# A change to a kernel

A Trainium2 kernel in raw Bass. Each change is traced through the code before it is run; then its result is given, and at the end why.

## The inputs

From the reference program:

~~~python
D_MODEL = 1024
BATCH = 1
SEQ = 256
DEPTH = 1
D_RNN = 1024
RNN_BLOCKS = 16
RNN_BW = D_RNN // RNN_BLOCKS
CONV_W = 4
LRU_C = 8.0
N_HEADS = 8
HEAD_DIM = 128
D_ATT = N_HEADS * HEAD_DIM
KV_RANK = 256
IDX_HEADS = 8
IDX_DIM = 64
TOPK_MAX = 256
Q_BLOCK = 128
N_BUCKETS = 32
MAX_DIST = 128
N_EXPERTS = 16
N_GROUPS = 4
EXPERTS_PER_GROUP = N_EXPERTS // N_GROUPS
TOP_K_EXPERTS = 2
D_EXPERT = 512
ALPHA = (2 * DEPTH) ** 0.25
BETA = (8 * DEPTH) ** -0.25
LN_EPS = 1e-5
RMS_EPS = 1e-6
SPLITS = (D_RNN, D_RNN, D_ATT, KV_RANK, IDX_HEADS * IDX_DIM, IDX_DIM, IDX_HEADS, D_MODEL, D_MODEL)
D_IN = sum(SPLITS)
SPLIT_AT = tuple(int(v) for v in np.cumsum(SPLITS)[:-1])
kernel_name = "hybrid_rglru_dsa_groupmoe_deepnorm"
_drawn_inputs = setup_inputs
def setup_inputs(seed: int = 0) -> dict:
    key = jax.random.key(seed)
    ks = jax.random.split(key, 24)
    f32 = jnp.float32
    L = DEPTH
    def nrm(k, shape, scale):
        return jax.random.normal(k, shape, f32) * scale
    u = jax.random.uniform(ks[9], (L, D_RNN), f32, 0.9, 0.999)
    a0 = u ** (1.0 / LRU_C)
    lru_lambda = jnp.log(a0) - jnp.log1p(-a0)
    return {
        "x": nrm(ks[0], (BATCH, SEQ, D_MODEL), 1.0),
        "w_in": nrm(ks[1], (L, D_MODEL, D_IN), D_MODEL ** -0.5),
        "conv_w": nrm(ks[2], (L, CONV_W, D_RNN), CONV_W ** -0.5),
        "conv_b": nrm(ks[3], (L, D_RNN), 0.01),
        "lru_wa": nrm(ks[4], (L, RNN_BLOCKS, RNN_BW, RNN_BW), RNN_BW ** -0.5),
        "lru_ba": nrm(ks[5], (L, D_RNN), 0.01),
        "lru_wx": nrm(ks[6], (L, RNN_BLOCKS, RNN_BW, RNN_BW), RNN_BW ** -0.5),
        "lru_bx": nrm(ks[7], (L, D_RNN), 0.01),
        "lru_lambda": lru_lambda,
        "kv_norm": 1.0 + nrm(ks[8], (L, KV_RANK), 0.02),
        "w_uk": nrm(ks[10], (L, N_HEADS, KV_RANK, HEAD_DIM), KV_RANK ** -0.5),
        "w_uv": nrm(ks[11], (L, N_HEADS, KV_RANK, HEAD_DIM), KV_RANK ** -0.5),
        "proj_rnn": nrm(ks[12], (L, D_RNN, D_MODEL), D_RNN ** -0.5),
        "proj_att": nrm(ks[13], (L, D_ATT, D_MODEL), D_ATT ** -0.5),
        "w_out": nrm(ks[14], (L, D_MODEL, D_MODEL), BETA * D_MODEL ** -0.5),
        "ln1_g": 1.0 + nrm(ks[15], (L, D_MODEL), 0.02),
        "ln1_b": nrm(ks[16], (L, D_MODEL), 0.01),
        "w_router": nrm(ks[17], (D_MODEL, N_EXPERTS), D_MODEL ** -0.5),
        "router_bias": nrm(ks[18], (N_EXPERTS,), 0.01),
        "exp_w_gate": nrm(ks[19], (L, N_EXPERTS, D_MODEL, D_EXPERT), D_MODEL ** -0.5),
        "exp_w_up": nrm(ks[20], (L, N_EXPERTS, D_MODEL, D_EXPERT), D_MODEL ** -0.5),
        "exp_w_down": nrm(ks[21], (L, N_EXPERTS, D_EXPERT, D_MODEL), BETA * D_EXPERT ** -0.5),
        "ln2_g": 1.0 + nrm(ks[22], (L, D_MODEL), 0.02),
        "ln2_b": nrm(ks[23], (L, D_MODEL), 0.01),
        "rel_bias": nrm(jax.random.fold_in(key, 99), (N_BUCKETS, N_HEADS), 0.1),
    }
def setup_inputs(seed=0):
    import zlib
    import numpy as np
    out = dict(_drawn_inputs(seed))
    spreads = {}
    factors = {'conv_b': 11.475,
     'lru_ba': 192.604,
     'lru_bx': 64.0,
     'kv_norm': 8.0,
     'ln2_g': 22.71,
     'ln2_b': 46.606,
     'rel_bias': 4.384,
     'ln1_b': 3.211}
    for name, (base, spread) in spreads.items():
        noise = np.random.default_rng([zlib.crc32(name.encode()), seed]).standard_normal(out[name].shape)
        drawn = base * np.exp(spread * noise) if base else spread * noise
        out[name] = __import__('jax').numpy.asarray(drawn.astype(out[name].dtype))
    for name, factor in factors.items():
        out[name] = (out[name] * factor).astype(out[name].dtype)
    return out
~~~

## The kernel

This version passes the check below. Parts that the changes do not touch are left out, as marked.

~~~python
from contextlib import ExitStack
import numpy as np
import concourse.bass as bass
from concourse import mybir
F32 = mybir.dt.float32
F32R = mybir.dt.float32r
I32 = mybir.dt.int32
U32 = mybir.dt.uint32
ALU = mybir.AluOpType
ACT = mybir.ActivationFunctionType
AX = mybir.AxisListType
P = 128
D = 1024
S = 256
KC = D // P
TT = S // P
# ... lines 17 to 38 left out
SUBS = 4
# ... lines 40 to 43 left out
U0, G1, D0, U1, G0_NEXT, D1, U0_NEXT = 1, 2, 3, 4, 5, 6, 7
# ... lines 45 to 51 left out
RING = 8
SPREAD_BANKS = (7, 2, 3, 4)
BANKS = 4
def mixer_pieces():
# ... lines 56 to 63 left out
    out += [("pa", c) for c in range(KC)] + [("wo", c) for c in range(KC)]
# ... lines 65 to 68 left out
def mixer_jobs():
# ... lines 70 to 76 left out
    return out + [("pa", c) for c in range(KC)]
JOBS = mixer_jobs()
JOB_AT = {key: j for j, key in enumerate(JOBS)}
SCORE_HEADS = [(0, 2, 4, 6), (1, 3, 5, 7), (0, 2), (1, 3), (4, 6), (5, 7)]
EARLY = (8, 11, 14, 17)
BY_DVE = {"ckv", "q", "v", "pr", "pa"}
def emptied_count(j):
    mine = JOBS[j][0] in BY_DVE
    return mine, sum((k in BY_DVE) == mine for k, _ in JOBS[:j + 1])
def jobs_to_free(i):
    kind, c = PIECES[i]
    last = {"ckv": ("ckv", 1), "uk": ("k", 4 * c + 3), "uv": ("v", 3)}.get(kind, (kind, c))
    return JOB_AT[last] + 1
def hybrid_layer(nc, x, xT, wp, w_widx, conv_w, conv_b, lru_w, lru_ba, lru_bx, lam, kvn, ln1_g, ln1_b,
                 w_router, router_bias, w_gate, w_up, w_down, ln2_g, ln2_b, rel_bias, bucket_hot, out):
    with ExitStack() as ctx:
# ... lines 93 to 96 left out
        def sem(name):
            return ctx.enter_context(nc.semaphore(name))
# ... lines 99 to 112 left out
        x1 = split(page(A_), a=TT)
        conv = split(page(B_), a=KC)
        kT = split(page(B_), a=HEADS)
        acc = split(page(B_), a=TT)
# ... lines 117 to 125 left out
        lnv = split(page(T_), a=2)
# ... lines 127 to 135 left out
        ring = sb("ring", [P, RING, 1024])
# ... lines 137 to 154 left out
        ln2v = split(xrnn_flat, a=2)
# ... lines 156 to 158 left out
        before = sb("before", [P, P])
# ... lines 160 to 175 left out
        ckvT = sb("ckvT", [P, CC, S])
        wid = sb("wid", [P, TT, IDX_HEADS])
        stat = sb("stat", [P, 16])
        sc = sb("sc", [P, 3 * P])
        work = sb("work", [P, 3 * P])
        top = sb("top", [P, 8])
        bm = sb("bm", [P, 2, 3 * P])
        lg_at = next_address()
        lg = sb("lg", [P, 2, 3 * P])
        heS = nc.alloc_sbuf_tensor_at("heS", [P, FC, 2, SLOTS], F32R, offset=lg_at)
        moe_bm = bm[:, :, :].rearrange("p a b -> p (a b)")
        hot = split(moe_bm[:, 0:256], a=TT)
        hotc = split(moe_bm[:, 256:512], a=TT)
        spread = split(moe_bm[:, 512:768], a=TT)
        pT = sb("pT", [P, 3 * P])
        bhot = pT[0:BUCKETS, :]
        hst = sb("hst", [P, 2, 8])
        stats = sb("stats", [P, TT, 2, 6])
        mv = sb("mv", [P, TT, 4])
        rt = sb("rt", [P, TT, 96])
        cnt = sb("cnt", [P, 4])
        cnt_i = sb("cnt_i", [P, 4], I32)
        tmpm = lg[:, 0, 0:S]
        ps = [ctx.enter_context(nc.psum_tensor(f"ps{i}", [P, 512], F32)) for i in range(8)]
        s_small = sem("small_loaded")
# ... lines 201 to 206 stand in the diff
        s_bput = sem("bias_stored")
        s_toep = sem("toeplitz_loaded")
        s_tfp = sem("toeplitz_in_psum")
        s_tf = sem("toeplitz_ready")
        s_ln1 = sem("ln1_vectors")
        s_ln2 = sem("ln2_vectors")
        s_const = sem("constants")
        s_job = sem("job_done")
        s_actE = sem("emptied_by_act")
        s_dveE = sem("emptied_by_dve")
        s_sq = sem("ckv_squares")
        s_ms = sem("ckv_mean_squares")
        s_rms = sem("ckv_root")
        s_ckv = sem("ckv_ready")
        s_ckvTp = sem("ckvT_in_psum")
        s_ckvT = sem("ckvT_ready")
        s_scp = sem("scores_in_psum")
        s_relu = sem("relu_done")
        s_racc = sem("relu_used")
        s_bvp = sem("bias_in_psum")
        s_spe = sem("exp_lambda")
        s_sp = sem("softplus_ready")
        s_conv = sem("conv_ready")
        s_at = sem("decay_ready")
        s_sqa = sem("sqrt_arg")
# ... lines 232 to 247 left out
        s_x1 = sem("x1_ready")
# ... lines 249 to 274 left out
        s_htl = sem("hiddenT_lo_ready")
        s_ye = sem("y_half_copied")
        s_ys = sem("y_ready")
        s_gp = sem("spread_in_psum")
        s_g = sem("spread_ready")
        s_sp4 = sem("spread_out_in_psum")
        s_start = sem("accumulator_started")
        s_ac = sem("accumulated")
        s_fin = sem("result_ready")
        s_out = sem("result_stored")
        s_v = sem("vector_chain")
        s_a = sem("scalar_chain")
        s_p = sem("pool_chain")
        SMALL = 14
        block = ctx.enter_context(nc.Block())
        def piece(i):
            return ring[:, i % RING, :]
        def expert_ap(u, p, e):
            src = (w_gate, w_up, w_down)[u]
            return src[bass.ds(p * 2 + e, 1), :, :].rearrange("o p a -> (o p) a")
        @block.sync
        def _(sp_e):
            sp_e.dma_start(xT_sb, xT).then_inc(s_xT, 16)
            def ring_load(n):
                i, m = LOADS[n]
                if i >= RING:
# ... lines 301 to 307 stand in the diff
                sp_e.dma_start(dst, src).then_inc(s_small, 16)
            for n in (1, 2, 3):
                ring_load(n)
            sp_e.wait_ge(s_lruz, 1)
            for par in range(2):
                for m in range(2):
                    sp_e.dma_start(lruw[64 * par:64 * par + 64, :, m, 64 * par:64 * par + 64],
                                   lru_w[par, m].rearrange("i c j -> i c j")).then_inc(s_lruw, 16)
            for n in range(4, len(LOADS)):
                ring_load(n)
                if n == 6:
                    sp_e.wait_ge(s_bvec, 1)
                    sp_e.dma_start(scratch, bvec[:, :]).then_inc(s_bput, 16)
                if n in EARLY:
                    e, u = divmod(EARLY.index(n), 3)
                    sp_e.dma_start(ew[e][u][:, :], expert_ap(u, 0, e)).then_inc(s_wl[e][u], 16)
                if LOADS[n][0] <= PIECE_AT[("gr", 2)] < LOADS[n][0] + 2:
                    sp_e.wait_ge(s_conv, KC)
                    sp_e.wait_ge(s_bput, 16)
                    sp_e.dma_start(toep_rev, bass.AP(tensor=scratch.tensor, offset=scratch.offset,
                                                     ap=[[1, P], [3 * P, HEADS], [1, S]])).then_inc(s_toep, 16)
                if LOADS[n][0] <= PIECE_AT[("wo", 0)] < LOADS[n][0] + 2:
                    sp_e.wait_ge(s_job, JOB_AT[("q", HEADS - 1)] + 1)
                    sp_e.dma_start(x_sb, x.rearrange("(t p) d -> p t d", p=P)).then_inc(s_x, 16)
                    sp_e.wait_ge(s_bm, HEADS)
                    sp_e.dma_start(lnv[:, 0, :], ln1_g.partition_broadcast(P)).then_inc(s_ln1, 16)
                    sp_e.dma_start(lnv[:, 1, :], ln1_b.partition_broadcast(P)).then_inc(s_ln1, 16)
            sp_e.wait_ge(s_dveE, emptied_count(JOB_AT[("pa", KC - 1)])[1])
            sp_e.dma_start(ew[1][1][:, :], expert_ap(1, 0, 1)).then_inc(s_wl[1][1], 16)
            sp_e.wait_ge(s_wo, 2 * TT)
            sp_e.dma_start(ew[1][2][:, :], expert_ap(2, 0, 1)).then_inc(s_wl[1][2], 16)
            sp_e.dma_start(ln2v[:, 0, :], ln2_g.partition_broadcast(P)).then_inc(s_ln2, 16)
            sp_e.dma_start(ln2v[:, 1, :], ln2_b.partition_broadcast(P)).then_inc(s_ln2, 16)
            def load_pair(n, p, g0, d1=D1):
                for e, u, place in ((0, 0, g0), (0, 1, U0), (1, 0, G1), (0, 2, D0), (1, 1, U1), (1, 2, d1)):
                    sp_e.wait_ge(s_sub, n * (SUBS * PER_PAIR) + (SUBS * (place + 1) + DEPTH))
                    sp_e.dma_start(ew[e][u][:, :], expert_ap(u, p, e)).then_inc(s_wl[e][u], 16)
            def load_round(b):
                load_pair(PAIRS * b, 1, 0)
                with sp_e.Fori(1, PAIRS - 1) as p:
                    load_pair(p + PAIRS * b, p + 1, -1)
            load_round(0)
            sp_e.wait_ge(s_cnt, 1)
            def further(b):
                with sp_e.If(sp_e.value_load(cnt_i[0:1, b:b + 1], min_val=0, max_val=1)):
                    load_pair(PAIRS * b - 1, 0, -1, D1 - 1)
                    load_round(b)
# ... lines 355 to 365 stand in the diff
            pool.memset(ident[:, :], 0.0).then_inc(s_p, 1)
            pool.memset(flip[:, :], 0.0).then_inc(s_p, 1)
            pool.memset(before[:, :], 1.0).then_inc(s_p, 1)
            pool.memset(causal[:, :], 0.0).then_inc(s_p, 1)
            pool.memset(ones[:, :], 1.0).then_inc(s_const, 1)
            pool.wait_ge(s_p, 4)
            pool.affine_select(out=flip[:, :], in_=flip[:, :], compare_op=ALU.not_equal, fill=1.0, base=1 - P,
                               pattern=[[1, P]], channel_multiplier=1).then_inc(s_const, 1)
            pool.affine_select(out=ident[:, :], in_=ident[:, :], compare_op=ALU.not_equal, fill=1.0, base=0,
                               pattern=[[-1, P]], channel_multiplier=1).then_inc(s_const, 1)
            pool.affine_select(out=before[:, :], in_=before[:, :], compare_op=ALU.is_gt, fill=0.0, base=0,
                               pattern=[[1, P]], channel_multiplier=-1).then_inc(s_const, 1)
            pool.affine_select(out=causal[:, :], in_=causal[:, :], compare_op=ALU.is_ge, fill=FILL, base=P,
                               pattern=[[-1, S]], channel_multiplier=1).then_inc(s_const, 1)
            pool.iota(slot_no[:, :], pattern=[[1, ROUNDS * SLOTS]], base=0, channel_multiplier=0,
                      allow_small_or_imprecise_dtypes=True).then_inc(s_const, 1)
            pool.wait_ge(s_mask, 1)
            pool.wait_ge(s_tf, 4)
            for h in range(HEADS):
                if h >= 2:
                    pool.wait_ge(s_bmu, h - 1)
                pool.tensor_tensor(bm[:, h % 2, 0:P], toep[:, h, P:S], work[:, 0:P], ALU.add)
                pool.tensor_tensor(bm[:, h % 2, P:3 * P], toep[:, h, :], work[:, P:3 * P], ALU.add).then_inc(s_bm, 1)
            def low(n, e, u, place):
                for r in POOL_PARTS[u == 2]:
                    pool.wait_ge(s_hi, n * (SUBS * PER_PAIR) + (SUBS * place + r + 1))
                    pool.tensor_tensor(lo[e][u][:, r * SUB:(r + 1) * SUB], ew[e][u][:, r * SUB:(r + 1) * SUB],
                                       whi[:, place % 2 * SUBS + r, :].bitcast(F32), ALU.subtract).then_inc(s_lop, 1)
            def pair(n, last=False):
# ... lines 395 to 398 left out
                if not last:
                    low(n, 0, 0, G0_NEXT)
                low(n, 1, 2, D1 - 1 if last else D1)
# ... lines 402 to 416 left out
        def _(act):
# ... lines 418 to 425 left out
            def job(kind, c):
                j = JOB_AT[(kind, c)]
                act.wait_ge(s_job, j + 1)
                return ps[j % BANKS]
# ... lines 430 to 500 left out
            def high(n, e, u, place, parts=range(SUBS)):
                act.wait_ge(s_wl[e][u], (n + 1 if place in (G0_NEXT, U0_NEXT) and e == 0 and u < 2 else n) * 16 + 16)
                for r in parts:
                    act.wait_ge(s_sub, n * (SUBS * PER_PAIR) + (SUBS * place + r + 1))
                    act.activation(whi[:, place % 2 * SUBS + r, :], ew[e][u][:, r * SUB:(r + 1) * SUB], ACT.Copy).then_inc(s_hi, 1)
# ... lines 506 to 523 left out
                act.wait_ge(s_gs, n * 2 + (e + 2))
                act.activation(gsb, gsb, ACT.Silu).then_inc(s_si, 1)
            def hidden_T(n, e):
                act.wait_ge(s_htp, n * 2 + (e + 2))
                act.activation(heS[:, :, 0, :], ps[2][:, 0:FC * SLOTS].rearrange("p (a b) -> p a b", a=FC),
                               ACT.Copy).then_inc(s_ht, 1)
            def y_half(n, e, place):
                product_done(n, place)
                act.wait_ge(s_sp4, n * 4 + 1)
                for f in range(2):
                    act.activation(ysb[64 * e:64 * e + 64, f * 512:(f + 1) * 512],
                                   ps[5 + f][64 - 64 * e:128 - 64 * e, :], ACT.Copy).then_inc(s_ye, 1)
            def pair(n, par, first=False, last=False):
                if not first:
                    y_half(n - 1, 1, D1)
                silu(n, 0)
                high(n, 1, 0, G1)
                up_half(n, 0, U0)
                high(n, 0, 2, D0)
                gate_half(n, 1, G1)
                high(n, 1, 1, U1, (0, 1))
                hidden_T(n, 0)
                if not last:
                    gathered(n + 1, 0, 1 - par)
                    gathered(n + 1, 1, 1 - par)
                high(n, 1, 1, U1, (2, 3))
# ... lines 550 to 557 stand in the diff
                    high(n, 1, 2, D1)
                hidden_T(n, 1)
                if last:
                    y_half(n, 1, D1 - 1)
                else:
                    gate_half(n, 0, G0_NEXT)
                    high(n, 0, 1, U0_NEXT)
            def all_pairs(b):
                n = PAIRS * b
                if b:
                    high(n, 0, 0, 0)
                    high(n, 0, 1, U0)
                gathered(n, 0, 0)
                gathered(n, 1, 0)
                gate_half(n, 0, 0)
                pair(n, 0, first=True)
                with act.Fori(1, PAIRS - 1, 2) as p:
                    pair(p + n, 1)
                    pair(p + (n + 1), 0)
                pair(n + PAIRS - 1, 1, last=True)
            def deviation(t):
                act.wait_ge(s_var, t + 1)
                act.activation(mv[:, t, 2:3], mv[:, t, 2:3], ACT.Sqrt).then_inc(s_std, 1)
            def x1_T(t):
                for k in range(2):
                    act.wait_ge(s_x1Tp, 2 * t + k + 1)
                    act.activation(x1T[:, 4 * k:4 * k + 4, t * P:(t + 1) * P],
                                   ps[4 + k][:, :].rearrange("p (a b) -> p a b", a=4), ACT.Copy).then_inc(s_x1T, 1)
            deviation(0)
            x1_T(0)
            act.wait_ge(s_wo, 2 * TT)
            high(0, 0, 0, 0, (0, 1))
            deviation(1)
            high(0, 0, 0, 0, (2, 3))
            x1_T(1)
            for t in range(TT):
                act.wait_ge(s_rl, t + 1)
                act.activation(rt[:, t, 0:EXPERTS], ps[6 + t][:, 0:EXPERTS], ACT.Sigmoid).then_inc(s_aff, 1)
            high(0, 0, 1, U0)
            act.activation(stat[:, 8:9], ones[:, 0:1], ACT.Silu)
            for t in range(TT):
                act.activation(acc[:, t, :], x1[:, t, :], ACT.Copy, scale=ALPHA).then_inc(s_start, 1)
            all_pairs(0)
            def further(b):
                with act.If(act.value_load(cnt_i[0:1, b:b + 1], min_val=0, max_val=1)):
                    all_pairs(b)
                    if b + 1 < ROUNDS:
                        further(b + 1)
            further(1)
            for t in range(TT):
                act.wait_ge(s_var, TT + t + 1)
                act.activation(mv[:, t, 2:3], mv[:, t, 2:3], ACT.Sqrt).then_inc(s_std, 1)
        @block.tensor
        def _(pe):
# ... lines 612 to 618 stand in the diff
                if j >= BANKS:
                    by_dve, n = emptied_count(j - BANKS)
                    pe.wait_ge(s_dveE if by_dve else s_actE, n)
                return ps[j % BANKS]
            for free, count in ((s_htp, 1), (s_sp4, 1), (s_sub, DEPTH)):
                pe.sem_inc(free, count)
            def stay_awake(bank, count):
                for i in range(count):
                    pe.matmul(ps[bank][:, 0:P], ident[:, :], ident[:, :], start=(i == 0), stop=(i == count - 1))
            pe.wait_ge(s_const, 6)
            stay_awake(7, 9)
            pe.wait_ge(s_xT, 16)
            for c in range(CC):
                w = need("ckv", c).rearrange("p (k n) -> p k n", k=KC)
                for t in range(TT):
                    for k in range(KC):
                        ins = pe.matmul(ps[t][:, c * P:(c + 1) * P], xT_sb[:, k, t * P:(t + 1) * P], w[:, k, :],
                                        start=(k == 0), stop=(k == KC - 1))
            pe.wait_ge(s_small, 11 * 16)
            for t in range(TT):
                for k in range(KC):
                    ins = pe.matmul(ps[t][:, RANK:RANK + IDX_HEADS], xT_sb[:, k, t * P:(t + 1) * P], widx_w[:, k, :],
                                    start=(k == 0), stop=(k == KC - 1))
                ins.then_inc(s_job, 1)
            def plain(kind, c, rhs, wait=None):
                w = need(kind, c)
# ... lines 645 to 696 left out
            for h in range(HEADS):
                w = need("uk", h // 4).rearrange("p (h c d) -> p h c d", h=4, c=CC)
# ... lines 699 to 702 left out
            wv = [need("uv", c) for c in range(CC)]
# ... lines 704 to 712 left out
            def logits(h):
                pe.wait_ge(s_dveE, emptied_count(JOB_AT[("q", h)])[1])
                pe.wait_ge(s_actE, emptied_count(JOB_AT[("k", h)])[1])
# ... lines 716 to 719 left out
                pe.matmul(o[:, P:3 * P], q_sb[:, h, P:S], kT[:, h, :], start=True, stop=True).then_inc(s_lp, 1)
            def probs_T(h):
                pe.wait_ge(s_pn, h + 1)
                if h >= 1:
                    pe.wait_ge(s_pt, h)
                for i in range(3):
                    ins = pe.transpose(ps[6][:, i * P:(i + 1) * P], lg[:, h % 2, i * P:(i + 1) * P], ident[:, :])
                ins.then_inc(s_ptp, 1)
            def values(h):
                pe.wait_ge(s_pt, h + 1)
                if h >= 1:
                    pe.wait_ge(s_o, h)
                pe.matmul(ps[7][:, 0:S], v_sb[:, 0, h * HD:(h + 1) * HD], pT[:, 0:S], start=True, stop=False)
                pe.matmul(ps[7][:, P:S], v_sb[:, 1, h * HD:(h + 1) * HD], pT[:, S:3 * P], start=False,
                          stop=True).then_inc(s_op, 1)
            for h in range(HEADS + 1):
                if h < HEADS:
                    logits(h)
                if h + 2 < HEADS:
                    plain("q", h + 2, xT_sb)
                if h >= 1:
                    probs_T(h - 1)
                if h < HEADS:
                    plain("pr", h, gel, (s_y, 1))
                if h >= 1:
# ... lines 745 to 757 stand in the diff
                    ins.then_inc(s_wo, 1)
            for t in range(TT):
                pe.wait_ge(s_x1, t + 1)
                for k in range(2):
                    if t >= 1:
                        pe.wait_ge(s_x1T, 2 * t - 1 + k)
                    for i in range(4):
                        ins = pe.transpose(ps[4 + k][:, i * P:(i + 1) * P],
                                           x1[:, t, (4 * k + i) * P:(4 * k + i + 1) * P], ident[:, :])
                    ins.then_inc(s_x1Tp, 1)
                for k in range(KC):
                    pe.wait_ge(s_x1T, 2 * t + k // 4 + 1)
                    ins = pe.matmul(ps[6 + t][:, 0:EXPERTS], x1T[:, k, t * P:(t + 1) * P], router_w[:, k, :],
                                    start=(k == 0), stop=(k == KC - 1))
                ins.then_inc(s_rl, 1)
                stay_awake(0, (10, 28)[t])
            pe.wait_ge(s_msk, TT)
            m0, m1 = rt[:, 0, 32:48], rt[:, 1, 32:48]
            pe.matmul(ps[2][:, 0:16], before[:, :], m0, start=True, stop=True)
            pe.matmul(ps[2][:, 16:32], ones[:, :], m0, start=True, stop=False)
            pe.matmul(ps[2][:, 16:32], before[:, :], m1, start=False, stop=True).then_inc(s_pos, 1)
            pe.matmul(ps[5][:, 0:16], ones[:, :], m0, start=True, stop=False)
            pe.matmul(ps[5][:, 0:16], ones[:, :], m1, start=False, stop=True).then_inc(s_pos, 1)
            def gather(k):
                for i in range(4):
                    for t in range(TT):
                        ins = pe.matmul(ps[3 + k][:, i * P:(i + 1) * P],
                                        x1[:, t, (4 * k + i) * P:(4 * k + i + 1) * P], hot[:, t, :],
# ... lines 786 to 811 left out
                    ins.then_inc(s_sub, 1)
            def hidden_T(n, e):
                pe.wait_ge(s_he, n * 2 + (e + 2))
                pe.wait_ge(s_htl, n * 2 + (e + 1))
                pe.wait_ge(s_ac, n * 4 + 1)
                pe.sem_inc(s_turn, 1)
                for f in range(FC):
                    ins = pe.transpose(ps[2][:, f * SLOTS:(f + 1) * SLOTS], he[:, f * P:(f + 1) * P],
                                       ident[0:SLOTS, 0:SLOTS])
                ins.then_inc(s_htp, 1)
            def down(n, e, place):
                pe.wait_ge(s_htl, n * 2 + (e + 2))
                pe.wait_ge(s_ys, n * 4 + (2 * e + 1))
                for r in parts(n, 2, place):
                    for f in range(2):
                        hi_r = whi[:, place % 2 * SUBS + r, f * 512:(f + 1) * 512]
                        lo_r = lo[e][2][:, r * D + f * 512:r * D + (f + 1) * 512]
                        stat = heS[:, r, :, :].rearrange("p a b -> p (a b)")
                        pe.matmul(ps[5 + f][:, :], stat, hi_r, start=(r == 0), stop=False)
                        ins = pe.matmul(ps[5 + f][:, :], stat, lo_r, start=False, stop=(r == FC - 1))
                    ins.then_inc(s_sub, 1)
            def spread_T(n):
                pe.wait_ge(s_hotc, n + 1)
                pe.wait_ge(s_ac, n * 4 + 1)
                for t in range(TT):
                    ins = pe.transpose(ps[7][:, t * P:(t + 1) * P], hotc[:, t, :], ident[:, :])
# ... lines 838 to 848 stand in the diff
                hidden(n, 0, 1, U0, par)
                if not first:
                    spread_out(n - 1, 2)
                hidden(n, 1, 0, G1, par)
                if not last:
                    gather_next(n, 0)
                hidden_T(n, 0)
                if not last:
                    gather_next(n, 1)
                down(n, 0, D0)
                hidden(n, 1, 1, U1, par)
                if not last:
                    hidden(n, 0, 0, G0_NEXT, 1 - par)
                hidden_T(n, 1)
                spread_T(n)
                down(n, 1, D1 - 1 if last else D1)
                if last:
                    spread_out(n, 1)
            def all_pairs(b):
                n = PAIRS * b
                pe.wait_ge(s_hot, n + 1)
                pe.wait_ge(s_ac, n * 4 + 1)
                gather(0)
                gather(1)
                hidden(n, 0, 0, 0, 0)
                pair(n, 0, first=True)
# ... lines 875 to 877 left out
                pair(n + PAIRS - 1, 1, last=True)
# ... lines 879 to 886 left out
        def _(dve):
# ... lines 888 to 892 left out
            def job(kind, c):
                j = JOB_AT[(kind, c)]
                dve.wait_ge(s_job, j + 1)
                return ps[j % BANKS]
            for free in (s_he, s_ac, s_gs, s_us, s_htl, s_xgl, s_ys):
# ... lines 898 to 920 left out
            for t in range(TT):
                b = job("ckv", t)
                dve.tensor_scalar(ckv[:, t, :], b[:, 0:RANK], stat[:, 6 + t:7 + t], None, ALU.mult).then_inc(s_ckv, 1)
                dve.tensor_scalar(wid[:, t, :], b[:, RANK:RANK + IDX_HEADS], IDX_HEADS ** -0.5, None,
                                  ALU.mult).then_inc(s_dveE, 1)
            dve.wait_ge(s_dveE, 2)
# ... lines 927 to 951 left out
            def convolve(c):
                dve.wait_ge(s_actE, emptied_count(JOB_AT[("xr", c)])[1])
# ... lines 954 to 965 left out
            dve.wait_ge(s_actE, emptied_count(JOB_AT[("lru", KC - 1)])[1])
# ... lines 967 to 982 left out
            for i in range(4):
                dve.tensor_copy(v_sb[:, i // 2, (i % 2) * 512:(i % 2) * 512 + 512], job("v", i)[:, :]).then_inc(s_dveE, 1)
            def q_out(h):
                dve.tensor_scalar(q_sb[:, h, :], job("q", h)[:, 0:S], HD ** -0.5, None, ALU.mult).then_inc(s_dveE, 1)
            q_out(0)
            q_out(1)
            for h in range(HEADS):
                b = h % 2
                dve.wait_ge(s_lp, h + 1)
                dve.wait_ge(s_bm, h + 1)
                if h >= 2:
                    dve.wait_ge(s_ptp, h - 1)
                o = ps[4 + b]
                link(dve.tensor_tensor_reduce(lg[:, b, 0:P], o[:, 0:P], bm[:, b, 0:P], 1.0, -3.0e38, ALU.add, ALU.max,
                                              hst[:, b, 0:1]))
                ins = dve.tensor_tensor_reduce(lg[:, b, P:3 * P], o[:, P:3 * P], bm[:, b, P:3 * P], 1.0, -3.0e38,
                                               ALU.add, ALU.max, hst[:, b, 1:2])
                ins.then_inc(s_bmu, 1)
                dve.wait_ge(s_bmu, h + 1)
                dve.tensor_scalar(hst[:, b, 2:4], hst[:, b, 0:2], -1.0, None, ALU.mult).then_inc(s_lm, 1)
                if h + 2 < HEADS:
                    q_out(h + 2)
                dve.wait_ge(s_exp, 2 * h + 2)
                link(dve.reciprocal(hst[:, b, 6:8], hst[:, b, 4:6]))
                link(dve.tensor_scalar(lg[:, b, 0:P], lg[:, b, 0:P], hst[:, b, 6:7], None, ALU.mult))
                dve.tensor_scalar(lg[:, b, P:3 * P], lg[:, b, P:3 * P], hst[:, b, 7:8], None, ALU.mult).then_inc(s_pn, 1)
                dve.tensor_tensor(merged[:, h, :], job("pr", h)[:, 0:S], sig_r[:, h, :], ALU.mult).then_inc(s_dveE, 1)
            for c in range(KC):
# ... lines 1011 to 1017 stand in the diff
                    link(dve.bn_stats(stats[:, t, f, :], zt[:, f * 512:(f + 1) * 512]))
                link(dve.bn_aggr(mv[:, t, 0:2], stats[:, t, :, :].rearrange("p a b -> p (a b)")))
                dve.tensor_scalar(mv[:, t, 2:3], mv[:, t, 1:2], LN_EPS, None, ALU.add).then_inc(s_var, 1)
# ... lines 1021 to 1026 stand in the diff
                for t in range(TT):
                    make(t).then_inc(s_v, 1)
                chain[0] += TT
                dve.wait_ge(s_v, chain[0])
            def route():
                aff, sel, cho, gat = (rt[:, :, 16 * i:16 * i + 16] for i in range(4))
                dve.wait_ge(s_aff, TT)
                link(dve.tensor_tensor(sel, aff, rb_sb[:, :].unsqueeze(1).to_broadcast([P, TT, EXPERTS]), ALU.add))
                t8, i8, gs, a4 = rt[:, :, 64:72], rt[:, :, 72:80], rt[:, :, 80:88], rt[:, :, 88:92]
                s4 = sel.rearrange("p t (g e) -> p t g e", e=PER_GROUP)
                hi = t8.rearrange("p t (g e) -> p t g e", e=2)
                lo_ = i8.rearrange("p t (g e) -> p t g e", e=2)
                link(dve.tensor_tensor(hi, s4[:, :, :, 0:2], s4[:, :, :, 2:4], ALU.max))
                link(dve.tensor_tensor(lo_, s4[:, :, :, 0:2], s4[:, :, :, 2:4], ALU.min))
                link(dve.memset(gs, big))
                b4, c4 = gat[:, :, 0:4], gat[:, :, 4:8]
                link(dve.tensor_tensor(a4, hi[:, :, :, 0], hi[:, :, :, 1], ALU.max))
                link(dve.tensor_tensor(b4, hi[:, :, :, 0], hi[:, :, :, 1], ALU.min))
                link(dve.tensor_tensor(c4, lo_[:, :, :, 0], lo_[:, :, :, 1], ALU.max))
                link(dve.tensor_tensor(b4, b4, c4, ALU.max))
                link(dve.tensor_tensor(gs[:, :, 0:4], a4, b4, ALU.add))
                both(lambda t: dve.max(t8[:, t, :], gs[:, t, :]))
                both(lambda t: dve.max_index(i8[:, t, :].bitcast(U32), t8[:, t, :], gs[:, t, :]))
                link(dve.tensor_copy(a4[:, :, 0:1], i8[:, :, 0:1].bitcast(U32)))
                both(lambda t: dve.tensor_scalar(gat[:, t, 0:4], slot_no[:, 0:4], a4[:, t, 0:1], big, ALU.not_equal, ALU.mult))
                both(lambda t: dve.tensor_tensor(
                    cho[:, t, :].rearrange("p (g e) -> p g e", e=PER_GROUP), s4[:, t],
                    gat[:, t, 0:4].unsqueeze(2).to_broadcast([P, GROUPS, PER_GROUP]), ALU.add))
                both(lambda t: dve.max(t8[:, t, :], cho[:, t, :]))
                both(lambda t: dve.max_index(i8[:, t, :].bitcast(U32), t8[:, t, :], cho[:, t, :]))
                link(dve.tensor_copy(a4[:, :, 0:2], i8[:, :, 0:2].bitcast(U32)))
                both(lambda t: dve.tensor_scalar(gat[:, t, :], slot_no[:, 0:16], a4[:, t, 0:1], None, ALU.is_equal))
                both(lambda t: dve.scalar_tensor_tensor(cho[:, t, :], slot_no[:, 0:16], a4[:, t, 1:2], gat[:, t, :],
                                                        ALU.is_equal, ALU.add))
                link(dve.tensor_tensor(gat, cho, aff, ALU.mult))
                link(dve.tensor_reduce(a4[:, :, 2:3], gat, AX.X, ALU.add))
                link(dve.reciprocal(a4[:, :, 3:4], a4[:, :, 2:3]))
                for t in range(TT):
                    dve.tensor_scalar(gat[:, t, :], gat[:, t, :], a4[:, t, 3:4], None, ALU.mult).then_inc(s_msk, 1)
            def low(n, e, u, place, parts=range(SUBS)):
                for r in VEC_PARTS[u == 2]:
                    if r not in parts:
                        continue
                    dve.wait_ge(s_hi, n * (SUBS * PER_PAIR) + (SUBS * place + r + 1))
                    dve.tensor_tensor(lo[e][u][:, r * SUB:(r + 1) * SUB], ew[e][u][:, r * SUB:(r + 1) * SUB],
                                      whi[:, place % 2 * SUBS + r, :].bitcast(F32), ALU.subtract).then_inc(s_lo, 1)
            dve.wait_ge(s_x, 16)
            dve.wait_ge(s_ln1, 32)
            for t in range(TT):
                def residual(f):
# ... lines 1077 to 1083 stand in the diff
            dve.wait_ge(s_msk, TT)
            link(dve.scalar_tensor_tensor(rt[:, :, 64:80], ps[2][:, 0:32].rearrange("p (t e) -> p t e", t=TT), 1.0,
                                          rt[:, :, 32:48], ALU.add, ALU.mult))
            link(dve.tensor_scalar(rt[:, :, 64:80], rt[:, :, 64:80], -1.0, None, ALU.add))
            def one_hots(p, b):
                src = slot_no[:, SLOTS * b:SLOTS * (b + 1)].unsqueeze(1).to_broadcast([P, 2, SLOTS])
                for t in range(TT):
                    ins = dve.tensor_tensor(hot[:, t, :].rearrange("p (e s) -> p e s", e=2), src,
                                            rt[:, t, bass.ds(p * 2 + 64, 2)].unsqueeze(2).to_broadcast([P, 2, SLOTS]),
                                            ALU.is_equal)
                ins.then_inc(s_hot, 1)
            def gate_hots(p):
                for t in range(TT):
                    ins = dve.tensor_tensor(hotc[:, t, :].rearrange("p (e s) -> p e s", e=2),
                                            hot[:, t, :].rearrange("p (e s) -> p e s", e=2),
                                            rt[:, t, bass.ds(p * 2 + 48, 2)].unsqueeze(2).to_broadcast([P, 2, SLOTS]),
                                            ALU.mult)
                ins.then_inc(s_hotc, 1)
            one_hots(0, 0)
            dve.wait_ge(s_hot, 1)
            gate_hots(0)
            dve.wait_ge(s_pos, 2)
            link(dve.tensor_reduce(cnt[:, 0:1], ps[5][:, 0:16], AX.X, ALU.max))
            for b in range(1, ROUNDS):
                link(dve.tensor_scalar(cnt[:, b:b + 1], cnt[:, 0:1], float(SLOTS * b), None, ALU.is_gt))
            dve.tensor_copy(cnt_i[:, :], cnt[:, :]).then_inc(s_cnt, 1)
# ... lines 1110 to 1130 left out
            def y_sum(n, e):
                for f in range(2):
                    dve.wait_ge(s_ye, n * 4 + (2 * e + f + 1))
                    y = ysb[64 * e:64 * e + 64, f * 512:(f + 1) * 512]
                    dve.tensor_tensor(y, ps[5 + f][64 * e:64 * e + 64, :], y, ALU.add).then_inc(s_ys, 1)
            def accumulate(n):
                dve.wait_ge(s_ac, n * 4 + 1)
                for i, bank in enumerate(SPREAD_BANKS):
                    t, f = i // 2, i % 2
                    dve.wait_ge(s_sp4, n * 4 + (i + 2))
                    a = acc[:, t, f * 512:(f + 1) * 512]
                    dve.tensor_tensor(a, ps[bank][:, :], a, ALU.add).then_inc(s_ac, 1)
            def pair(n, par, pn, b, first=False, last=False):
                if not first:
                    y_sum(n - 1, 1)
                if not last:
# ... lines 1147 to 1156 left out
                if not last:
                    gathered(n + 1, 0, 1 - par)
                low(n, 1, 1, U1, (0,))
                if not last:
# ... lines 1161 to 1163 left out
                if last:
                    low(n, 1, 2, D1 - 1)
                    hidden(n, 1)
                else:
                    low(n, 0, 0, G0_NEXT)
                    hidden(n, 1)
                    low(n, 1, 2, D1)
                hidden_T(n, 1)
                if not last:
# ... lines 1173 to 1175 left out
                if not last:
                    dve.wait_ge(s_hot, n + 2)
                    gate_hots(pn)
                if last:
# ... lines 1180 to 1184 left out
            def all_pairs(b):
                n = PAIRS * b
                if b:
                    dve.wait_ge(s_xgp, n * 2)
                    dve.wait_ge(s_hotc, n)
                    one_hots(0, b)
                    dve.wait_ge(s_hot, n + 1)
                    gate_hots(0)
                    low(n, 0, 0, 0)
                low(n, 0, 1, U0, (0,))
                gathered(n, 0, 0)
                gathered(n, 1, 0)
                low(n, 0, 1, U0, (1, 2, 3))
                gate_sum(n, 0)
                pair(n, 0, 1, b, first=True)
                with dve.Fori(1, PAIRS - 1, 2) as p:
                    pair(p + n, 1, p + 1, b)
                    pair(p + (n + 1), 0, p + 2, b)
                pair(n + PAIRS - 1, 1, None, b, last=True)
            dve.wait_ge(s_start, TT)
            all_pairs(0)
            dve.wait_ge(s_cnt, 1)
            def further(b):
                with dve.If(dve.value_load(cnt_i[0:1, b:b + 1], min_val=0, max_val=1)):
                    all_pairs(b)
                    if b + 1 < ROUNDS:
                        further(b + 1)
# ... lines 1212 to 1218 stand in the diff
    sizes = (1024, 1024, HEADS * HD, RANK, IDX_HEADS * IDX_DIM, IDX_DIM, IDX_HEADS, D, D)
    w_xr, w_g, w_q, w_ckv, w_qi, w_ki, w_wi, w_gr, w_ga = np.split(w_in, np.cumsum(sizes)[:-1], axis=1)
    def cols(w, c):
        return w[:, c * P:(c + 1) * P].reshape(KC, P, P).transpose(1, 0, 2).reshape(P, 1024)
    by_kind = {"ckv": w_ckv, "qidx": w_qi, "xr": w_xr, "g": w_g, "gr": w_gr, "ga": w_ga, "q": w_q,
               "pr": a["proj_rnn"][0], "pa": a["proj_att"][0], "kidx": np.concatenate([w_ki, w_ki], axis=1)}
    uk, uv = a["w_uk"][0], a["w_uv"][0]
    pieces = []
    for kind, c in PIECES:
        if kind == "uk":
            w = uk[4 * c:4 * c + 4].reshape(4, CC, P, HD).transpose(2, 0, 1, 3).reshape(P, 1024)
        elif kind == "uv":
            w = uv[:, c * P:(c + 1) * P, :].transpose(1, 0, 2).reshape(P, 1024)
        elif kind == "wo":
            w = a["w_out"][0][c * P:(c + 1) * P, :]
        else:
            w = cols(by_kind[kind], c)
        pieces.append(w)
    def features(v, n=KC):
        return v.reshape(n, P).T
    lru = np.stack([a["lru_wa"][0], a["lru_wx"][0]])
    lru = lru.reshape(2, KC, 2, 64, 64).transpose(2, 0, 3, 1, 4)
    dist = np.maximum(255 - np.arange(3 * P), 0)
    far = BUCKETS // 2 + (np.log(np.maximum(dist, 1).astype(np.float32) / (BUCKETS // 2))
                          / np.log(MAX_DIST / (BUCKETS // 2)) * (BUCKETS // 2)).astype(np.int32)
    bucket = np.where(dist < BUCKETS // 2, dist, np.minimum(far, BUCKETS - 1))
    g = {
        "x": x, "xT": x.T.reshape(KC, P, S).transpose(1, 0, 2), "wp": np.stack(pieces),
# ... lines 1247 to 1269 left out
~~~

## The check

Each version is built for the chip and then run in the instruction-level simulator with its race detector on. The run must end, and the outputs must be finite and agree with the reference within bounds. A version can fail by a data race, a semaphore race, a deadlock, NaN or inf, wrong values, a read of memory that it has not written, or a refusal by the build. The simulator fills memory that was never written with NaN and refuses most reads of bytes that still belong to an earlier tile.

## Change 1, to the kernel above

~~~diff
--- before.py
+++ after.py
@@ -201,6 +201,7 @@
         s_xT = sem("xT_loaded")
         s_lruw = sem("lruw_loaded")
         s_lruz = sem("lruw_zeroed")
+        s_first = sem("first_piece_loaded")
         s_ring = [sem(f"ring_loaded{i}") for i in range(RING // 2)]
         s_x = sem("x_loaded")
         s_bvec = sem("bias_vector")
@@ -301,7 +302,8 @@
                     sp_e.wait_ge(s_job, jobs_to_free(i + m - 1 - RING))
                 sp_e.dma_start(ring[:, i % RING:i % RING + m, :],
                                wp[i:i + m, :, :].rearrange("a p b -> p a b")).then_inc(s_ring[n % 4], 16)
-            ring_load(0)
+            sp_e.dma_start(ring[:, 0, :], wp[0, :, :]).then_inc(s_first, 16)
+            sp_e.dma_start(ring[:, 1, :], wp[1, :, :]).then_inc(s_ring[0], 16)
             for dst, src in ((widx_w[:, :, :], w_widx), (cw, conv_w), (cb, conv_b), (ba, lru_ba), (bx, lru_bx),
                              (lam_sb, lam), (kvn_sb, kvn), (router_w[:, :, :], w_router), (relb[:, :], rel_bias),
                              (bhot, bucket_hot), (rb_sb[:, :], router_bias.partition_broadcast(P))):
@@ -355,11 +357,12 @@
                     if b + 1 < ROUNDS:
                         further(b + 1)
             further(1)
-            sp_e.wait_ge(s_fin, 1)
-            sp_e.dma_start(out[0:P, :], acc[:, 0, :]).then_inc(s_out, 16)
-            sp_e.wait_ge(s_fin, 2)
-            sp_e.dma_start(out[P:S, :], acc[:, 1, :]).then_inc(s_out, 16)
-            sp_e.wait_ge(s_out, 32)
+            for t in range(TT):
+                for f in range(2):
+                    sp_e.wait_ge(s_fin, 2 * t + f + 1)
+                    half = slice(f * 512, (f + 1) * 512)
+                    sp_e.dma_start(out[t * P:(t + 1) * P, half], acc[:, t, half]).then_inc(s_out, 16)
+            sp_e.wait_ge(s_out, 2 * TT * 16)
         @block.gpsimd
         def _(pool):
             pool.memset(page(T_), 0.0).then_inc(s_lruz, 1)
@@ -550,8 +553,9 @@
                 silu(n, 1)
                 y_half(n, 0, D0)
                 if last:
-                    high(n, 1, 2, D1 - 1)
+                    high(n, 1, 2, D1 - 1, (0, 1, 2))
                     up_half(n, 1, U1)
+                    high(n, 1, 2, D1 - 1, (3,))
                 else:
                     high(n, 0, 0, G0_NEXT)
                     up_half(n, 1, U1)
@@ -612,7 +616,10 @@
             def need(kind, c):
                 i = PIECE_AT[(kind, c)]
                 n = i // 2
-                pe.wait_ge(s_ring[n % 4], 16 * (n // 4 + 1))
+                if i == 0:
+                    pe.wait_ge(s_first, 16)
+                else:
+                    pe.wait_ge(s_ring[n % 4], 16 * (n // 4 + 1))
                 return piece(i)
             def start_job(kind, c):
                 j = JOB_AT[(kind, c)]
@@ -745,13 +752,13 @@
                     values(h - 1)
             for c in range(KC):
                 plain("pa", c, oT, (s_o, HEADS))
-            last = emptied_count(JOB_AT[("pa", KC - 1)])[1]
-            pe.wait_ge(s_dveE, last)
-            for k in range(0, KC, 1):
-                need("wo", k)
+            pe.wait_ge(s_dveE, emptied_count(JOB_AT[("pa", BANKS)])[1])
             for t in range(TT):
                 for f in range(2):
                     for k in range(KC):
+                        if t == 0 and f == 0:
+                            need("wo", k)
+                            pe.wait_ge(s_dveE, emptied_count(JOB_AT[("pa", k)])[1])
                         ins = pe.matmul(ps[2 * t + f][:, :], merged[:, k, t * P:(t + 1) * P],
                                         piece(PIECE_AT[("wo", k)])[:, f * 512:(f + 1) * 512],
                                         start=(k == 0), stop=(k == KC - 1))
@@ -838,11 +845,12 @@
                 ins.then_inc(s_gp, 1)
             def spread_out(n, gathers):
                 pe.wait_ge(s_g, n + 1)
-                pe.wait_ge(s_ys, n * 4 + 5)
                 pe.wait_ge(s_htl, n * 2 + 3)
                 pe.wait_ge(s_xgl, n * 2 + (2 * gathers + 1))
                 for i, bank in enumerate(SPREAD_BANKS):
                     t, f = i // 2, i % 2
+                    if t == 0:
+                        pe.wait_ge(s_ys, n * 4 + (4 + f))
                     pe.matmul(ps[bank][:, :], spread[:, t, :], ysb[:, f * 512:(f + 1) * 512], start=True,
                               stop=True).then_inc(s_sp4, 1)
             def pair(n, par, first=False, last=False):
@@ -1011,7 +1019,7 @@
                 link(dve.tensor_tensor(tmpm, job("pa", c)[:, 0:S], sig_a[:, c, :], ALU.mult))
                 dve.tensor_tensor(merged[:, c, :], merged[:, c, :], tmpm, ALU.add).then_inc(s_dveE, 1)
                 dve.wait_ge(s_dveE, emptied_count(JOB_AT[("pa", c)])[1])
-            def norm(t, zt, gv, bv, count, made=None):
+            def norm(t, zt, gv, count, made=None):
                 for f in range(2):
                     if made:
                         made(f)
@@ -1021,6 +1029,7 @@
                 link(dve.scalar_tensor_tensor(zt, zt, mv[:, t, 0:1], gv, ALU.subtract, ALU.mult))
                 dve.wait_ge(s_std, count)
                 link(dve.reciprocal(mv[:, t, 3:4], mv[:, t, 2:3]))
+            def scale_shift(t, zt, bv):
                 return dve.scalar_tensor_tensor(zt, zt, mv[:, t, 3:4], bv, ALU.mult, ALU.add)
             big = -3.0e38
             def both(make):
@@ -1077,7 +1086,8 @@
                     dve.wait_ge(s_wo, 2 * t + f + 1)
                     link(dve.scalar_tensor_tensor(x1[:, t, f * 512:(f + 1) * 512], x_sb[:, t, f * 512:(f + 1) * 512], ALPHA,
                                                   ps[2 * t + f][:, :], ALU.mult, ALU.add))
-                norm(t, x1[:, t, :], lnv[:, 0, :], lnv[:, 1, :], t + 1, residual).then_inc(s_x1, 1)
+                norm(t, x1[:, t, :], lnv[:, 0, :], t + 1, residual)
+                scale_shift(t, x1[:, t, :], lnv[:, 1, :]).then_inc(s_x1, 1)
             low(0, 0, 0, 0)
             route()
             dve.wait_ge(s_pos, 1)
@@ -1212,7 +1222,10 @@
             further(1)
             dve.wait_ge(s_ln2, 32)
             for t in range(TT):
-                norm(t, acc[:, t, :], ln2v[:, 0, :], ln2v[:, 1, :], TT + t + 1).then_inc(s_fin, 1)
+                norm(t, acc[:, t, :], ln2v[:, 0, :], TT + t + 1)
+                for f in range(2):
+                    half = slice(f * 512, (f + 1) * 512)
+                    scale_shift(t, acc[:, t, half], ln2v[:, 1, half]).then_inc(s_fin, 1)
 def laid_out(a):
     a = {k: np.ascontiguousarray(v) for k, v in a.items()}
     x, w_in = a["x"][0], a["w_in"][0]
~~~

### Trace

1. Hunks in the diff's order:
   - New semaphore `s_first`.
   - The first ring load is split: slot 0 signals `s_first`, slot 1 signals `s_ring[0]`.
   - The result is stored in four column halves, on `s_fin` 1..4 and `s_out` 64.
   - ACT, last pair: part 3 of `high(n, 1, 2, D1 - 1)` moves behind `up_half(n, 1, U1)`.
   - `need` takes `s_first` for piece 0.
   - PE output product: the wait for every "pa" emptying becomes a wait for pa 4, plus per-k waits inside t=0, f=0. Banks 0..3, `merged`, the wo slots.
   - `spread_out`: the `s_ys` wait is split by half.
   - DVE: `norm` loses its final operation, which becomes `scale_shift`; both callers change.

2. Does the split load leave a count short? Piece 0 goes to `ring[:, 0, :]` with `s_first` +16, and piece 1 to slot 1 with `s_ring[0]` +16. The ckv pieces are 0 and 1. `need("ckv", 0)` waits for `s_first` 16, and `need("ckv", 1)` has i=1, n=0 and waits for `s_ring[0]` 16. Load 4 (pieces 8, 9) brings `s_ring[0]` to 32 only after `s_job` reaches `jobs_to_free(1)`, the count of ckv job 1, which PE raises after both pieces are consumed. One DMA at a time is in flight on `s_ring[0]`, so the Trainium skill's DMA warning about two transfers filling one count is met. Source and destination are both [128, 1024]. Closed.

3. Can a store read an unfinished half? `norm` ends in `link(dve.reciprocal(...))`, so `mv[:, t, 3:4]` is waited for before `scale_shift`. The earlier in-place `scalar_tensor_tensor` is linked too. The increments are t0f0=1, t0f1=2, t1f0=3, t1f1=4, and SP waits for `2 * t + f + 1`: the same numbers. Store t0f0 reads columns 0..511 while DVE writes 512..1023, which are disjoint. Four stores give 64 = `2 * TT * 16`. For x1, `scale_shift(...)` over the full row carries `s_x1`. No caller uses the return value of `norm`, which is now None. Closed.

4. Can moving ACT part 3 close a cycle? For place 4, r=3, `high` waits for `s_sub` at n*24+20, lower than U1's full completion at n*24+16+DEPTH if DEPTH is at least 4. DVE runs `low(n, 1, 2, D1 - 1)` before `hidden(n, 1)`, so if `VEC_PARTS` holds r=3, DVE waits for ACT to leave `up_half`. PE's U1 product needs the hi parts of U1, issued earlier on ACT, and the lo parts of U1, issued earlier on DVE and Pool. The body of `up_half` is left out. Its buffer is reused after the previous hidden, e=0, which DVE issues before this `low`. No cycle shows in the printed lines. `s_hi` still rises in part order, so each lo reader gets its own slot.

5. Does spreading on a half of `ysb` read too soon? DVE primes `s_ys` to 1. `y_sum(n, 0)` makes it n*4+2 and +3; `y_sum(n, 1)` makes it +4 after f=0 and +5 after f=1. PE waits for +4 before i=0, which reads columns 0..511 of both experts, and +5 before i=1. Entries i=2, 3 follow both. The output banks are 7, 2, 3, 4, while DVE's f=1 sum is in bank 6. Closed.

6. Is every operand of the output product ready? At t=0, f=0 trip k calls `need("wo", k)` and waits for the emptying of pa k, whose increment sits on the final add into `merged[:, c, :]`. Trips 0, 4 and 7 cover merged 0, 4 and 7. After trip 7 everything is covered, so banks 1, 2 and 3 are written after all emptyings. Only bank 0 is opened early.

7. Which job last held bank 0? Jobs use `ps[j % BANKS]` with BANKS=4. Kinds visible in the code:
   - ckv 2, qidx 4 (512/128), kidx 1: 7.
   - xr 8, lru 8, g 8, gr 8, ga 8: 40.
   - k 8 (from `("k", 4 * c + 3)`), v 4, q 8, pr 8: 28.
   
   That is 75 before "pa", and `mixer_jobs` returns `out + [("pa", c) ...]`. So pa 0 is j=75, pa 4 is j=79, pa 5 is j=80, pa 6 is j=81, pa 7 is j=82. Banks: 79%4=3, 80%4=0, 81%4=1, 82%4=2. The body of `mixer_jobs` is left out, so an unseen kind could shift this. The scores, Toeplitz and bias products carry their own semaphores (`s_scp`, `s_tfp`, `s_bvp`), not `s_job`, so they are not evidence of additional jobs.

8. Is pa 5 out of bank 0 before the first wo matmul? PE has run pa 7, which needed the emptying of job 78 (pa 3). It then waits for pa 4's emptying, `need("wo", 0)` and pa 0's emptying, and issues `pe.matmul(ps[0][:, :], ..., start=True)`. DVE empties pa 5 after pa 4, with `tensor_tensor(tmpm, job("pa", c)[:, 0:S], ...)` reading ps[0]. No `s_dveE` count for pa 5 has been awaited; trip k=5 waits for it, five matmuls too late. `need("wo", 0)` rests on a load gated by `s_job`, a PE count, and by `s_bm`; neither includes this DVE read. The removed wait for pa 7's emptying used to cover it.

9. The Trainium skill's PSUM page states that TensorE writing and VectorE reading one bank and quadrant at once is a collision, and that such accesses need a semaphore. Here PE's write and DVE's read of the same bytes are unordered; even off a collision, pa 5 could be overwritten before it is used.

10. Weighing: the ring split, stores, ACT reorder and spread waits close. The bank 0 write rests on the count of 75 earlier jobs; if the hidden list made pa 4 land on bank 0, the new wait would be enough. On the visible kinds it lands on bank 3, so the forecast is an unordered access on ps[0] between the first wo matmul and DVE's read of pa 5, met before any value check.

Verdict before the run: it fails with a data race (chance of passing: 27 in 100).

### Result

The version failed with a data race.

~~~text
PsumBankConflict: PSUM bank conflict (core 0): PE WRITE(ps0) and the earlier DVE READ(ps0) both use PSUM bank 0, partitions 0-31, and nothing orders them: the earlier instruction is DVE instruction #218 and engine PE is only synchronized with DVE instructions through #217.
Prior Instruction I-8415 : DVE TensorTensor wait:S[job_done]>=81 out=[dt.float32@lg_set:[[768, 128], [1, 256]]] in=[dt.float32@ps0_set:[[512, 128], [1, 256]], dt.float32@pages_set+15616:[[20480, 128], [1, 256]]] op=AluOpType.mult  update:S[vector_chain]++1
Current Instruction I-4201 :  PE Matmult wait:S[emptied_by_dve]>=23 out=[dt.float32@ps0_set:[[512, 128], [1, 512]]] in=[dt.float32@ring_set+3072:[[8192, 128], [1, 512]], dt.float32@pages_set+16384:[[20480, 128], [1, 128]]] start_tensor_calc=True stop_tensor_calc=False tile_size=(128, 128) tile_position=(0, 0) 
~~~

## Trying a fix

Steps 7 and 8 found this fault. DVE #218, waiting `job_done>=81`, is the pa 5 multiply. PE's `emptied_by_dve>=23` is trip k=0's pa 0 wait, and #217 is the reach of the pa 4 wait. The repair must await pa 5, bank 0's last job.

~~~diff
--- before.py
+++ after.py
@@ -753,5 +753,5 @@
             for c in range(KC):
                 plain("pa", c, oT, (s_o, HEADS))
-            pe.wait_ge(s_dveE, emptied_count(JOB_AT[("pa", BANKS)])[1])
+            pe.wait_ge(s_dveE, emptied_count(JOB_AT[("pa", BANKS + 1)])[1])
             for t in range(TT):
                 for f in range(2):
~~~

The count rises from 27 to 28, and pa 5's final add follows its linked read of `ps[0]`, so bank 0 is free before its first write. Trips 6 and 7 still await pa 6 and pa 7 before banks 1 and 2 open. PE has already issued all pa jobs, so the longer wait closes no cycle. The main risk is a later fault in the ACT reorder or the `spread_out` waits that this one hid; both look ordered in the printed lines. Chance of passing: 90 in 100.

The patched version passed the check.

The run confirms that waiting for "pa" 5 orders PE's first write of bank 0 after DVE's read. It proves no other hunk alone, and the patched version was not run on a chip. The patch cures the fault. At t = 0, f = 0 only trips 6 and 7 can still wait for an emptying, so part of the intended overlap is given up. The forecast's "both look ordered in the printed lines" rests partly on `up_half`, whose body is left out.

## Why change 1 failed

A product that opens a rotating PSUM bank must be ordered after that bank's last reader, whatever operands it also waits for. The rule is from the race detector and from the Trainium skill's PSUM page: TensorE writing and VectorE reading one bank and quadrant at once collide on the chip. Before the change the wait for the last "pa" emptying protected all four banks. A chip would be harmed if the two overlap (not run).

The trace in hindsight. The forecast was right. Steps 7 and 8 decided it, and the message settles the doubt about a hidden job kind.

Step 4 is false twice. "For place 4, r=3" "n*24+20": `D1` is 6, so `D1 - 1` is 5 and the wait is n*24+24. "U1's full completion at n*24+16+DEPTH" should be n*24+20+DEPTH, as `SUBS * (place + 1) + DEPTH` gives for place 4. Its finding of no visible cycle does not depend on these values, and the patched version keeps that reorder.

Step 8 is false in one clause, that the load behind `need("wo", 0)` is gated "by `s_bm`". SP calls `ring_load(n)` for that load first and waits for `s_bm` only after it. The conclusion of step 8 stands, since neither wait would cover the DVE read.

Step 4 took 24 from `PER_PAIR`, step 2 the piece order and step 5 the prime of `s_ys` from left-out lines. Step 7 rested on the hidden job list.

To carry over. When a wait on the last emptying of rotating PSUM banks is narrowed to one job, compute job number modulo the bank count for the bank first written, and check that the awaited emptying comes no earlier than the last read of that bank. The emptying of that bank's last job is enough, and so is a later one on the same ordered count.
